# A change to a kernel

A Trainium2 kernel in Tile. Each change is traced through the code before it is run; then its result is given, and at the end why.

## The inputs

From the reference program:

~~~python
D_MODEL = 1024
BATCH = 1
SEQ = 1024
DEPTH = 1
D_MIX = D_MODEL
D_A = D_MIX // 2
D_B = D_MIX - D_A
HEAD_DIM = 64
N_GROUPS_A = D_A // HEAD_DIM
N_GROUPS_B = D_B // HEAD_DIM
K_SHORT = 3
K_CONFORMER = 31
K_FFN = 3
D_FF = 2816
D_IN = 3 * D_A + 2 * D_B
RMS_EPS = 1e-6
LN_EPS = 1e-5
kernel_name = "hybrid_shortconv_conformer_convffn_block"
_drawn_inputs = setup_inputs
def setup_inputs(seed: int = 0) -> dict:
    key = jax.random.key(seed)
    ks = jax.random.split(key, 16)
    f32 = jnp.float32
    def nrm(k, shape, scale):
        return jax.random.normal(k, shape, f32) * scale
    return {
        "x": jax.random.normal(ks[0], (BATCH, SEQ, D_MODEL), f32),
        "norm_mix_g": 1.0 + nrm(ks[1], (DEPTH, D_MODEL), 0.05),
        "w_in": nrm(ks[2], (DEPTH, D_MODEL, D_IN), D_MODEL ** -0.5),
        "conv_a_w": nrm(ks[3], (DEPTH, K_SHORT, D_A), K_SHORT ** -0.5),
        "conv_b_w": nrm(ks[4], (DEPTH, K_CONFORMER, D_B), K_CONFORMER ** -0.5),
        "conv_b_b": nrm(ks[5], (DEPTH, D_B), 0.02),
        "ln_b_g": 1.0 + nrm(ks[6], (DEPTH, D_B), 0.05),
        "ln_b_b": nrm(ks[7], (DEPTH, D_B), 0.02),
        "w_out": nrm(ks[8], (DEPTH, D_MIX, D_MODEL), D_MIX ** -0.5),
        "norm_ffn_g": 1.0 + nrm(ks[9], (DEPTH, D_MODEL), 0.05),
        "w_gate": nrm(ks[10], (DEPTH, D_MODEL, D_FF), D_MODEL ** -0.5),
        "w_up": nrm(ks[11], (DEPTH, D_MODEL, D_FF), D_MODEL ** -0.5),
        "conv_ffn_w": nrm(ks[12], (DEPTH, K_FFN, D_FF), K_FFN ** -0.5),
        "w_down": nrm(ks[13], (DEPTH, D_FF, D_MODEL), D_FF ** -0.5),
        "norm_final_g": 1.0 + nrm(ks[14], (D_MODEL,), 0.05),
    }
def setup_inputs(seed=0):
    import zlib
    import numpy as np
    out = dict(_drawn_inputs(seed))
    spreads = {}
    factors = {'conv_b_b': 4.19, 'ln_b_b': 7.642}
    for name, (base, spread) in spreads.items():
        noise = np.random.default_rng([zlib.crc32(name.encode()), seed]).standard_normal(out[name].shape)
        drawn = base * np.exp(spread * noise) if base else spread * noise
        out[name] = __import__('jax').numpy.asarray(drawn.astype(out[name].dtype))
    for name, factor in factors.items():
        out[name] = (out[name] * factor).astype(out[name].dtype)
    return out
~~~

## The kernel

This version passes the check below. Parts that the changes do not touch are left out, as marked.

~~~python
from contextlib import ExitStack
import concourse.bass as bass
import concourse.tile as tile
from concourse import mybir
from concourse._compat import with_exitstack
F32 = mybir.dt.float32
F32R = mybir.dt.float32r
AF = mybir.ActivationFunctionType
ALU = mybir.AluOpType
PSUM = bass.MemoryType.PSUM
P = 128
S = 1024
H = 512
D = 1024
KD = D // P
D_A = 512
NJ = D_A // P
NCT = 2560 // P
NF = 2816 // P
KC = 31
RMS_EPS = 1e-6
# ... lines 22 to 28 stand in the diff
WB, TB, NWU = 4, 5, 8
UW = S + 2 * UPAD
G_MIX, G_FFN, G_FIN = 0, 8, 16
W_A = 24
W_B = W_A + 3 * NJ
B_B = W_B + KC * NJ
LN_G = B_B + NJ
LN_B = LN_G + NJ
W_F = LN_B + NJ
NCONST = W_F + 3 * NF
@with_exitstack
def block_kernel(ctx: ExitStack, tc, xT, win01, win, wout, wgate, wup, wdown, consts, outT):
    nc = tc.nc
    def open_pool(name, bufs, side="left", **kw):
        return tc.alloc_tile_pool(name=name, bufs=bufs, side=side, reuse_waits="tile", **kw)
    cpool = open_pool("const", 1)
    apool = open_pool("arena", 1)
# ... lines 46 to 58 stand in the diff
    eps_r = cpool.tile([P, 1], F32, name="eps_r")
    eps_l = cpool.tile([P, 1], F32, name="eps_l")
    R = [apool.tile([P, 8, H], F32R, name=f"r{i}") for i in range(6)]
    u = ucp.tile([P, NJ * UW], F32, name="u")
    c = ucp.tile([P, NJ * S], F32, name="c")
    rr = rrp.tile([P, 2 * S], F32, name="rr")
    h1 = [(R[0], R[1]), (R[2], R[3])]
    yA = [R[4], R[5]]
    yB = [R[0], R[1]]
    xs = [c.rearrange("p (k t) -> p k t", t=H), u[:, : 8 * H].rearrange("p (k t) -> p k t", t=H)]
    ub = [u[:, i * UW : i * UW + S] for i in range(NJ)]
    cb = [c[:, i * S : i * S + S] for i in range(NJ)]
    xr = ub[:2] + cb + ub[2:]
    r1, rsq = rr[:, :S], rr[:, S:]
    r2 = r1
    def f32(ap):
        return ap.bitcast(F32)
    def pool(out, a, b, op):
        nc.gpsimd.tensor_tensor(out=out, in0=a, in1=b, op=op)
    def minus(eng, out, a, b):
        eng.tensor_tensor(out=out, in0=a, in1=b, op=ALU.subtract)
    def col(i):
        return cst[:, i : i + 1]
    def half(ap, h):
        return ap[h] if isinstance(ap, list) else ap[:, h * H : h * H + H]
    def scratch(name):
        return tmp.tile([P, S], F32, tag="t", name=name)
    def psum():
        return [ps.tile([P, H], F32, tag="mm", name="mm") for _ in range(2)]
    def urgent():
        return tc.high_priority(offset=3000)
    order = []
    for j in range(NJ):
        order += [("in", 16 + j), ("in", 12 + j)]
    for j in range(NJ):
        order += [("in", j), ("in", 8 + j), ("in", 4 + j)]
    N_IN = len(order)
    order += 2 * [("out", dt) for dt in range(KD)]
    N_OUT = len(order)
    def w_src(key):
        return (win if key[0] == "in" else wout)[key[1]]
    def hilo():
        return [wspl.tile([P, D], F32R, tag=t, name=t) for t in ("whi", "wlo")]
    def load_raw(p, tag, src, n=D):
        t = p.tile([P, n], F32, tag=tag, name=tag)
        nc.sync.dma_start(t, src)
        return t
    def split(y, hi, lo, lo_eng):
        nc.scalar.activation(hi, y, AF.Copy)
        minus(lo_eng, lo, y, f32(hi))
    prepped = {}
    def prep(idx):
        raw = load_raw(wraw, "raw", w_src(order[idx]))
        hi, lo = hilo()
        split(raw, hi, lo, nc.gpsimd if idx >= 6 else nc.vector)
        prepped[idx] = tuple(t.rearrange("p (k m) -> p k m", m=P) for t in (hi, lo))
    nprep = [0]
    def get(idx, ahead=2):
        while nprep[0] <= min(idx + ahead, len(order) - 1):
            prep(nprep[0])
            nprep[0] += 1
        return prepped[idx]
    def mm3(out, whi, wlo, hi, lo, first, last):
        nc.tensor.matmul(out, whi, hi, start=first, stop=False)
        nc.tensor.matmul(out, whi, lo, start=False, stop=False)
        nc.tensor.matmul(out, wlo, hi, start=False, stop=last)
    def mm_half(pt, w, acts, h):
        for k in range(KD):
            mm3(half(pt, h), w[0][:, k, :], w[1][:, k, :], *acts(h, k), k == 0, k == KD - 1)
    def mm_both(outs, ws, acts, hook=None):
        n = len(ws)
        for k, (wh, wl) in enumerate(ws):
            a = [acts(h, k) for h in range(2)]
            for w, z, s0, s1 in ((wh, 0, k == 0, False), (wh, 1, False, False), (wl, 0, False, k == n - 1)):
                for h in range(2):
                    nc.tensor.matmul(outs[h], w, a[h][z], start=s0, stop=s1)
            if hook:
                hook(k)
    def mm_tile(idx, acts, hook=None):
        whi, wlo = get(idx)
        pt = psum()
        mm_both(pt, [(whi[:, k, :], wlo[:, k, :]) for k in range(KD)], acts, hook)
        return pt
    def total_parts(a, eng):
        st = stp.tile([P, S], F32R, tag="st", name="st")
        hi, lo = st[:, :H], st[:, H:]
        nc.scalar.activation(hi, a, AF.Copy)
        minus(eng, lo, a, f32(hi))
        return hi, lo
    def total_of(hi, lo):
        m = psm.tile([P, H], F32, tag="sm", name="total")
# ... lines 150 to 152 left out
    def total(a, eng):
        return total_of(*total_parts(a, eng))
# ... lines 155 to 157 left out
    def a1(h, k):
# ... lines 159 to 163 left out
    nc.vector.memset(R[5][:, 0, :].bitcast(F32), 1.0)
    wu = psm.tile([P, H], F32, tag="sm", name="wu")
    for _ in range(NWU):
        nc.tensor.matmul(wu, ones_r, R[5][:, 0, :], start=True, stop=True)
    warm = cpool.tile([P, 1], F32, name="warm")
    nc.scalar.activation(warm, eps_r, AF.Sqrt)
    def load_h1(h, k):
        hi, lo = h1[h]
        x = xs[h][:, k, :]
        nc.scalar.activation(hi[:, k, :], x, AF.Copy, scale=col(G_MIX + k))
        nc.vector.scalar_tensor_tensor(lo[:, k, :], x, col(G_MIX + k), f32(hi[:, k, :]), ALU.mult, ALU.subtract)
    acc1 = [accp.tile([P, H], F32, tag=f"acc{h}", name=f"acc1{h}") for h in range(2)]
    def sq_h1(h, k):
# ... lines 177 to 179 left out
        else:
            sq = scratch("sq")
            nc.scalar.activation(sq[:, :H], x, AF.Square)
            eng = nc.gpsimd if h == 0 or k < 3 else nc.vector
            eng.tensor_tensor(out=acc1[h], in0=acc1[h], in1=sq[:, :H], op=ALU.add)
    def stat_h1(h):
        r = half(r1, h)
        std = scratch("std")[:, :H]
        rstd(total(acc1[h], nc.vector), std, r, eps_r, D)
        pool(half(rsq, h), r, r, ALU.mult)
    w01 = []
    for i in range(2):
        w01.append([wspl.tile([P, D], F32R, tag=t, name=f"{t}{i}").rearrange("p (k m) -> p k m", m=P) for t in ("whi", "wlo")])
    nprep[0] = 2
    raw01 = rr.rearrange("p (k i m) -> p k i m", i=2, m=P)
    def load_w01(a, b):
        nc.scalar.dma_start(raw01[:, a:b], win01[:, a:b])
    def split_w01(a, b):
        for i, (hi, lo) in enumerate(w01):
# ... lines 199 to 213 left out
    with tc.manual_schedule(engines={nc.tensor.engine}):
        for h in range(2):
            for k in range(KD):
# ... lines 217 to 221 left out
                for wz, xz in ((0, 0), (0, 1), (1, 0)):
                    for pt, w in zip((pg, pv), w01):
                        nc.tensor.matmul(pt[h], w[wz][:, k, :], a1(h, k)[xz], start=k + wz + xz == 0, stop=k == KD - 1 and wz == 1)
                sq_h1(h, k)
                if h == 1 and k == 3:
                    with urgent():
                        stat_h1(0)
        def late_stat(k):
            if k == 5:
                with urgent():
                    stat_h1(1)
        pg1 = mm_tile(2, a1, late_stat)
    def uj(j, a, n):
        return u[:, j * UW + a : j * UW + a + n]
    def b_tile(j, pg, pv):
        t = scratch(f"g{j}")
        with urgent():
            for h in range(2):
                g, r = half(t, h), half(r1, h)
# ... lines 241 to 244 left out
    for j in range(NJ):
        nc.gpsimd.memset(uj(j, 0, UPAD), 0.0)
        nc.gpsimd.memset(uj(j, UPAD + S, UPAD), 0.0)
    def conv_b(j, h, dve=True):
        fin = half(cb[j], h)
        acc = psm.tile([P, H], F32, tag="sm", name="cv") if dve else fin
        for k in range(KC):
            src = uj(j, UPAD + h * H + k - KC // 2, H)
            w = col(W_B + j * KC + k)
            if k == 0:
                nc.scalar.activation(acc, src, AF.Identity, scale=w, bias=col(B_B + j))
            elif not dve:
                t = accp.tile([P, H], F32, tag=f"acc{k % 2}", name="tap")
                nc.scalar.activation(t, src, AF.Copy, scale=w)
                pool(acc, acc, t, ALU.add)
            else:
                nc.vector.scalar_tensor_tensor(fin if k == KC - 1 else acc, src, w, acc, ALU.mult, ALU.add)
# ... lines 262 to 266 left out
                if next(g, 0) == 0:
                    gens.remove(g)
    def late():
        return tc.high_priority(offset=-LATE)
    LATE = 1200
    for j in range(NJ):
        if j:
            pg = pg1 if j == 1 else mm_tile(2 * j, a1)
            pv = mm_tile(2 * j + 1, a1)
        b_tile(j, pg, pv)
        with late():
            if j == 0:
                run(conv_b(0, 0), conv_b(0, 1))
            if j == 2:
                run(conv_b(1, 0), conv_b(2, 0))
            if j == 3:
                run(conv_b(3, 0), conv_b(2, 1))
                run(conv_b(3, 1))
            if j == 1:
                run(conv_b(1, 1, False))
    for j in range(NJ):
        base = 2 * NJ + 3 * j
        ph = mm_tile(base, a1)
        m = scratch(f"m{j}")
        y = scratch(f"y{j}")
        with urgent():
            for h in range(2):
                nc.scalar.activation(half(m, h), ph[h], AF.Copy)
        pc = mm_tile(base + 1, a1)
        with urgent():
            for h in range(2):
                nc.vector.tensor_tensor(out=half(m, h), in0=pc[h], in1=half(m, h), op=ALU.mult)
            pool(m, m, rsq, ALU.mult)
            nc.scalar.activation(y, m, AF.Copy, scale=col(W_A + 3 * j + 1))
            nc.vector.scalar_tensor_tensor(y[:, 1:], m[:, : S - 1], col(W_A + 3 * j), y[:, 1:], ALU.mult, ALU.add)
            nc.vector.scalar_tensor_tensor(y[:, : S - 1], m[:, 1:], col(W_A + 3 * j + 2), y[:, : S - 1], ALU.mult, ALU.add)
            pool(y, y, r1, ALU.mult)
        pb = mm_tile(base + 2, a1)
        with urgent():
            for h in range(2):
                nc.vector.tensor_tensor(out=half(y, h), in0=pb[h], in1=half(y, h), op=ALU.mult)
                split(half(y, h), yA[h][:, j, :], yA[h][:, NJ + j, :], nc.gpsimd)
    def layernorm(h):
        cc = [half(cb[j], h) for j in range(NJ)]
        s, std = half(ub[2 * h], 0), half(ub[2 * h], 1)
        q, r = half(ub[2 * h + 1], 0), half(ub[2 * h + 1], 1)
        nc.vector.tensor_tensor(out=s, in0=cc[0], in1=cc[1], op=ALU.add)
        nc.vector.tensor_tensor(out=s, in0=s, in1=cc[2], op=ALU.add)
        nc.vector.tensor_tensor(out=s, in0=s, in1=cc[3], op=ALU.add)
        m = total(s, nc.vector)
        for j in range(NJ):
            nc.vector.scalar_tensor_tensor(cc[j], m, -1.0 / D_A, cc[j], ALU.mult, ALU.add)
            nc.scalar.activation(q if j == 0 else s, cc[j], AF.Square)
            if j:
                nc.vector.tensor_tensor(out=q, in0=q, in1=s, op=ALU.add)
        rstd(total(q, nc.vector), std, r, eps_l, D_A)
        for j in range(NJ):
            nc.vector.tensor_tensor(out=cc[j], in0=cc[j], in1=r, op=ALU.mult)
            nc.scalar.activation(cc[j], cc[j], AF.Silu, scale=col(LN_G + j), bias=col(LN_B + j))
            split(cc[j], yB[h][:, j, :], yB[h][:, NJ + j, :], nc.vector)
    def y_of(h, k):
        t, j = (yA, k) if k < NJ else (yB, k - NJ)
        return t[h][:, j, :], t[h][:, NJ + j, :]
    def out_mm(pt, e, w, h, ks):
        for k in ks:
            mm3(half(pt, e), w[0][:, k, :], w[1][:, k, :], *y_of(h, k), k == 0, k == KD - 1)
    x2d = dpool.tile([KD, P, S], F32, name="x2d")
    yd = {o: dpool.tile([P, NCH * PPC, H], F32, name=f"yd{o}") for o in OPS}
    ytail = dpool.tile([NTAIL, P, S], F32, name="ytail")
    def out_done(pt, dt, h, acc):
        x = half(xr[dt], h)
        with urgent():
            nc.vector.tensor_tensor(out=x, in0=half(pt, dt % 2), in1=x, op=ALU.add)
        nc.sync.dma_start(x2d[dt, :, h * H : h * H + H], x)
        if dt == 0:
            nc.scalar.activation(acc, x, AF.Square)
        else:
            sq = scratch("sq")
            nc.scalar.activation(sq[:, :H], x, AF.Square)
            if h == 0:
# ... lines 347 to 353 stand in the diff
        for d in ds:
            nc.vector.scalar_tensor_tensor(blk(d, h), blk(d, h), col(G_FFN + d), half(r2, h), ALU.mult, ALU.mult)
    def to_op(o, d0, h):
        for i in range(4):
            split(blk(d0 + i, h), xop[o][:, i, :], xop[o][:, 4 + i, :], nc.vector)
    def diff(d0, d1, dst, eng):
        for i in range(4):
            (da, ha), (db, hb), (dd, hd) = d0, d1, dst
            eng.tensor_tensor(out=blk(dd + i, hd), in0=blk(da + i, ha), in1=blk(db + i, hb), op=ALU.subtract)
    def stat_r2(h, acc):
        std = scratch("std")[:, :H]
        rstd(total(acc, nc.vector), std, half(r2, h), eps_r, D)
    HEAD = 4
    accs2 = [accp.tile([P, H], F32, tag=f"acc{h}", name=f"acc2{h}") for h in range(2)]
    for h in range(2):
        pts, ws = {}, {}
        def start(dt):
            ws[dt] = get(N_IN + 8 * h + dt, 0 if h == 0 and dt < HEAD else 2)
            if dt % 2 == 0:
                pts[dt // 2] = psum()
        head = HEAD if h == 0 else 0
        for dt in range(head):
            start(dt)
            out_mm(pts[dt // 2], dt % 2, ws[dt], h, range(NJ - 1))
        if h == 0:
            with urgent():
                layernorm(0)
            layernorm(1)
        for dt in range(KD):
            nc.sync.dma_start(half(xr[dt], h), xT[h, :, dt])
            if dt >= head:
                start(dt)
            out_mm(pts[dt // 2], dt % 2, ws[dt], h, range(NJ - 1 if dt < head else 0, KD))
            out_done(pts[dt // 2], dt, h, accs2[h])
            if h == 1 and dt == 1:
                stat_r2(0, accs2[0])
                norm_x(0, range(KD))
                to_op("B11", 0, 0)
                to_op("B21", 4, 0)
    def g_job(f):
        raw = load_raw(wraw, "raw", wgate[f])
        hl = hilo()
# ... lines 396 to 458 stand in the diff
                x = self.x(o, k)
                for wz, xz in ((0, 0), (0, 1), (1, 0)):
# ... lines 461 to 508 stand in the diff
    def ff_done(f, g, v):
        cc = tt()
        w = W_F + 3 * f
        nc.scalar.activation(cc, g, AF.Copy, scale=col(w + 1))
        nc.vector.scalar_tensor_tensor(cc[:, 1:], g[:, : S - 1], col(w), cc[:, 1:], ALU.mult, ALU.add)
        nc.vector.scalar_tensor_tensor(cc[:, : S - 1], g[:, 1:], col(w + 2), cc[:, : S - 1], ALU.mult, ALU.add)
        nc.scalar.activation(cc, cc, AF.Silu)
        nc.vector.tensor_tensor(out=cc, in0=v, in1=cc, op=ALU.mult)
        if f >= NF - NTAIL:
            nc.sync.dma_start(ytail[f - (NF - NTAIL)], cc)
            return
        ys[f] = cc
        if f % 2 == 0:
            return
        ye, yo, t12, t34 = ys.pop(f - 1), ys.pop(f), tt(), tt()
        pool(half(t12, 0), half(ye, 1), half(ye, 0), ALU.subtract)
        pool(half(t12, 1), half(yo, 1), half(t12, 0), ALU.subtract)
        pool(half(t34, 0), half(yo, 1), half(ye, 1), ALU.subtract)
# ... lines 527 to 587 stand in the diff
        for e in range(2):
            nc.sync.dma_start(
# ... lines 590 to 658 stand in the diff
            tw[d] = parts(sl, 0, NTAIL)
# ... lines 660 to 672 stand in the diff
    def scale(d, h):
        x = half(xf[d], h)
        nc.scalar.activation(x, x, AF.Copy, scale=col(G_FIN + d))
    def done(b, d, h):
        x = half(xf[d], h)
        nc.vector.tensor_tensor(out=x, in0=b, in1=x, op=ALU.add)
        sq = scr("sq")[:, :H] if d else accs[h]
        nc.scalar.activation(sq, x, AF.Square)
        if d:
            nc.vector.tensor_tensor(out=accs[h], in0=accs[h], in1=sq, op=ALU.add)
    def fin(d, h, a, b, eng):
        x = xf[d][:, h * H + a : h * H + b]
        eng.tensor_tensor(out=x, in0=x, in1=rf[:, h * H + a : h * H + b], op=ALU.mult)
# ... lines 686 to 697 stand in the diff
            b = bank("y")
            tail_mm(b, d, 1)
            if d == 1:
                m0 = total3(*hp)
            done(b, d, 1)
            scale(d, 1)
            if d == 0:
                hp = total3_parts(accs[0])
            if d == 1:
                std = scr("std")[:, :H]
                nc.scalar.activation(std, m0, AF.Sqrt, bias=eps_r, scale=1.0 / D)
            if d == 2:
                nc.vector.reciprocal(rf[:, :H], std)
                for dd in range(KD):
                    fin(dd, 0, 0, H, nc.gpsimd)
                    if dd % 2:
                        store(dd // 2, 0, 0, H)
        last = bank("y")
        tail_mm(last, KD - 1, 1)
        x = half(xf[KD - 1], 1)
        sq, std = scr("sq")[:, :H], scr("std")[:, :H]
        ms = []
        for a, b in PIECES:
            nc.vector.tensor_tensor(out=x[:, a:b], in0=last[:, a:b], in1=x[:, a:b], op=ALU.add)
            nc.vector.tensor_tensor(out=sq[:, a:b], in0=x[:, a:b], in1=x[:, a:b], op=ALU.mult)
            m = bank("total")
            nc.tensor.matmul(m[:, a:b], ones, accs[1][:, a:b], start=True, stop=False)
            nc.tensor.matmul(m[:, a:b], ones, sq[:, a:b], start=False, stop=True)
            ms.append(m)
        for (a, b), m in zip(PIECES, ms):
            nc.scalar.activation(std[:, a:b], m[:, a:b], AF.Sqrt, bias=eps_r, scale=1.0 / D)
            if a == 0:
                scale(KD - 1, 1)
            nc.vector.reciprocal(rf[:, H + a : H + b], std[:, a:b])
            for d0, eng in ((0, nc.vector), (4, nc.gpsimd)):
                for d in range(d0, d0 + 4):
# ... lines 734 to 740 stand in the diff
    import concourse.bacc as bacc
    from concourse.bass_utils import run_bass_kernel_spmd
    a = {k: np.asarray(v) for k, v in inputs.items()}
    def cols(w, n):
        return w.reshape(KD, P, n, P).transpose(2, 1, 0, 3).reshape(n, P, D)
    def per(v, n):
        return v.reshape(n, P).T
    def taps(w, n):
        return w.reshape(-1, n, P).transpose(2, 1, 0).reshape(P, -1)
    win = cols(a["w_in"][0], NCT)
    arrays = {
        "xT": a["x"][0].T.reshape(KD, P, 2, H).transpose(2, 1, 0, 3),
        "win01": win[[16, 12]].reshape(2, P, KD, P).transpose(1, 2, 0, 3),
        "win": win,
        "wout": cols(a["w_out"][0], KD),
        "wgate": cols(a["w_gate"][0], NF),
        "wup": cols(a["w_up"][0], NF),
        "wdown": a["w_down"][0].reshape(NF, P, KD, P).transpose(2, 1, 0, 3),
        "consts": np.concatenate(
            [
                per(a["norm_mix_g"][0], KD),
                per(a["norm_ffn_g"][0], KD),
                per(a["norm_final_g"], KD),
                taps(a["conv_a_w"][0], NJ),
                taps(a["conv_b_w"][0], NJ),
                per(a["conv_b_b"][0], NJ),
                per(a["ln_b_g"][0], NJ),
                per(a["ln_b_b"][0], NJ),
                taps(a["conv_ffn_w"][0], NF),
            ],
            axis=1,
        ),
    }
    arrays = {k: np.ascontiguousarray(v) for k, v in arrays.items()}
    nc = bacc.Bacc("TRN2", target_bir_lowering=False, num_devices=1)
    args = [nc.dram_tensor(k, v.shape, F32, kind="ExternalInput").ap() for k, v in arrays.items()]
    out = nc.dram_tensor("outT", (KD, P, S), F32, kind="ExternalOutput").ap()
    with tile.TileContext(nc, schedule_with_timeline_sim=True) as tc:
        block_kernel(tc, *args, out)
    r = run_bass_kernel_spmd(nc, [arrays], core_ids=[0])
    y = r.results[0]["outT"].reshape(D, S).T
    return np.ascontiguousarray(y)[None]
~~~

## The check

Each version is built for the chip and then run in the instruction-level simulator with its race detector on. The run must end, and the outputs must be finite and agree with the reference within bounds. A version can fail by a data race, a semaphore race, a deadlock, NaN or inf, wrong values, a read of memory that it has not written, or a refusal by the build. The simulator fills memory that was never written with NaN and refuses most reads of bytes that still belong to an earlier tile. Tile gives a tile its slot at its first write; tiles of one tag take their slots in the order in which the code first writes them, while other ready work may be reordered; a deadlock over slots is found when the kernel is built. The race detector takes semaphore waits and drains, with what follows from them, as order. Queue order serves between TensorE's matmuls and transposes, except in the row-tile case below; on another engine it does not order a compute instruction's write after an earlier compute instruction's read, whatever the distance. It also counts as data races, when nothing orders them, two engines on one PSUM bank and 32-partition quadrant, reads included; two matmuls from different row tiles of one tiling mode into one bank and quadrant; and two Pool instructions in which different Q7 cores both read or both write the same 16 partitions, the cores being counted from each operand's start partition. A wait on an engine's compute instruction covers its earlier compute instructions. Most reads of SBUF or PSUM bytes last written under another tensor's name are refused, padding included.

## Change 1, to the kernel above

~~~diff
--- before.py
+++ after.py
@@ -22,7 +22,7 @@
 LN_EPS = 1e-5
 NCH, PPC = 3, 3
 NTAIL = NF - 2 * NCH * PPC
-NHEAD = 3
+NHEAD = 4
 UPAD = 16
 PIECES = [(0, 192), (192, 384), (384, 512)]
 OPS = ("B11", "B21", "T1", "T2", "T4", "T3", "B22")
@@ -46,13 +46,13 @@
     wraw = open_pool("wraw", 2)
     wspl = open_pool("wspl", WB)
     dpool = tc.alloc_tile_pool(name="dram", bufs=1, space=bass.MemoryType.DRAM)
+    ps = open_pool("ps", 6, space=PSUM)
+    psm = open_pool("psm", 2, space=PSUM)
     ucp = open_pool("uc", 1, side="right")
+    rrp = open_pool("rr", 1, side="right")
     tmp = open_pool("tmp", TB)
     accp = open_pool("accp", 1)
     stp = open_pool("stp", 1)
-    rrp = open_pool("rr", 1)
-    ps = open_pool("ps", 6, space=PSUM)
-    psm = open_pool("psm", 2, space=PSUM)
     cst = cpool.tile([P, NCONST], F32, name="cst")
     ones = cpool.tile([P, P], F32, name="ones")
     ones_r = cpool.tile([P, P], F32R, name="ones_r")
@@ -347,7 +347,7 @@
                 pool(acc, acc, sq[:, :H], ALU.add)
             else:
                 nc.vector.tensor_tensor(out=acc, in0=acc, in1=sq[:, :H], op=ALU.add)
-    xop = {"B11": R[2], "B21": R[3], "T1": R[0], "T2": R[4], "T4": R[1], "T3": R[5]}
+    xop = {"B11": R[2], "B21": R[3], "T1": R[0], "T4": R[4], "T3": R[1], "B22": R[5]}
     def blk(d, h):
         return half(xr[d], h)
     def norm_x(h, ds):
@@ -396,63 +396,45 @@
         split(raw, *hl, nc.vector)
         return raw, hl
     gj = {f: g_job(f) for f in range(NHEAD)}
-    with urgent():
-        stat_r2(1, accs2[1])
-        norm_x(1, range(4))
-        diff((0, 1), (0, 0), (0, 0), nc.vector)
-        to_op("T1", 0, 0)
-        norm_x(1, range(4, KD))
-    for p in (psm, ps, rrp, stp, accp, tmp):
-        p.release()
-    pf = open_pool("pf", 8, space=PSUM)
-    xo6 = open_pool("xo6", 1)
-    wsum = open_pool("wsum", 2)
-    rup = open_pool("rup", 1)
-    cpy = open_pool("cpy", 2)
-    xop["B22"] = xo6.tile([P, 8, H], F32R, name="xb22")
-    with urgent():
-        diff((4, 1), (0, 0), (0, 0), nc.vector)
-        to_op("T2", 0, 0)
-        diff((0, 0), (4, 0), (4, 0), nc.gpsimd)
-        diff((4, 1), (0, 1), (0, 1), nc.gpsimd)
-        to_op("T4", 4, 0)
-        to_op("T3", 0, 1)
-        to_op("B22", 4, 1)
-    ucp.release()
-    tp = open_pool("t", 6, side="right")
-    a22p = open_pool("a22", 2, side="right")
     def parts(hl, a, n):
         return [t[:, a : a + n * P].rearrange("p (k m) -> p k m", m=P) for t in hl]
     def g_parts(hl, n):
         return {"A11": parts(hl, 0, n), "A12": parts(hl, n * P, n)}
-    def s_job(n, g, v, sums, apool22):
-        w = n * P
-        s12 = sums.tile([P, 2 * w], F32, tag="s", name="s12")
-        s34 = sums.tile([P, 2 * w], F32, tag="s", name="s34")
-        pool(s12[:, :w], v[:, :w], v[:, w : 2 * w], ALU.add)
-        pool(s12[:, w:], s12[:, :w], g[:, :w], ALU.subtract)
-        pool(s34[:, :w], g[:, :w], v[:, :w], ALU.subtract)
-        pool(s34[:, w:], g[:, w : 2 * w], s12[:, w:], ALU.subtract)
-        h12 = [t[:, : 2 * w] for t in hilo()]
-        split(s12, *h12, nc.vector)
-        h22 = [apool22.tile([P, w], F32R, tag=t, name=t) for t in ("ahi", "alo")]
-        split(v[:, w : 2 * w], *h22, nc.vector)
-        h34 = [t[:, : 2 * w] for t in hilo()]
-        split(s34, *h34, nc.vector)
-        return {
-            "S1": parts(h12, 0, n), "S2": parts(h12, w, n), "S3": parts(h34, 0, n), "S4": parts(h34, w, n),
-            "A22": parts(h22, 0, n),
-        }
+    class Sums:
+        def __init__(self, n, eng=None):
+            self.n, self.w, self.eng = n, n * P, eng or nc.gpsimd
+        def sum_of(self, a, b, op):
+            t = wsum.tile([P, H], F32, tag="s", name="s")[:, : self.w]
+            self.eng.tensor_tensor(out=t, in0=a, in1=b, op=op)
+            return t
+        def first(self, g, v):
+            w, h12 = self.w, hilo()
+            s1 = self.sum_of(v[:, :w], v[:, w : 2 * w], ALU.add)
+            self.s2 = self.sum_of(s1, g[:, :w], ALU.subtract)
+            for i, s in enumerate((s1, self.s2)):
+                split(s, *[t[:, i * w : i * w + w] for t in h12], nc.vector)
+            return {"S1": parts(h12, 0, self.n), "S2": parts(h12, w, self.n)}
+        def second(self, g, v, pool22=None):
+            w = self.w
+            h22 = [pool22.tile([P, H], F32R, tag=t, name=t) for t in ("ahi", "alo")] if pool22 else hilo()
+            split(v[:, w : 2 * w], *[t[:, :w] for t in h22], nc.vector)
+            h34 = hilo()
+            s4 = self.sum_of(g[:, w : 2 * w], self.s2, ALU.subtract)
+            s3 = self.sum_of(g[:, :w], v[:, :w], ALU.subtract)
+            for i, s in enumerate((s3, s4)):
+                split(s, *[t[:, i * w : i * w + w] for t in h34], nc.vector)
+            return {"A22": parts(h22, 0, self.n), "S3": parts(h34, 0, self.n), "S4": parts(h34, w, self.n)}
     def bank(name):
-        return pf.tile([P, H], F32, tag="b", name=name)
-    def copy_of(b, name, p):
-        t = p.tile([P, H], F32, tag="c", name=name)
+        return ps.tile([P, H], F32, tag="mm", name=name)
+    def bank2(name):
+        return psm.tile([P, H], F32, tag="sm", name=name)
+    def copy_of(b, name):
+        t = cpy.tile([P, H], F32, tag="c", name=name)
         nc.scalar.activation(t, b, AF.Copy)
         return t
     class Pair:
-        def __init__(self, n, x, emit, done, cp):
-            self.n, self.x, self.emit, self.done, self.cp = n, x, emit, done, cp
-            self.w = {}
+        def __init__(self, n, x):
+            self.n, self.x, self.w = n, x, {}
         def mul(self, out, s, o, first=True):
             w, n = self.w[s], self.n
             for k in range(n):
@@ -461,48 +443,40 @@
                     nc.tensor.matmul(
                         out, w[wz][:, k, :], x[xz], start=first and k + wz + xz == 0,
                         stop=k == n - 1 and wz == 1, skip_group_check=not first)
-        def m1(self):
+        def m1(self, copy=True):
             self.a = bank("a")
             self.mul(self.a, "A11", "B11")
+            if copy:
+                with urgent():
+                    self.after1()
+        def m2(self):
+            self.b = bank2("b")
+            self.mul(self.b, "A12", "B21")
             with urgent():
-                self.a0 = copy_of(self.a, "a0", self.cp)
-        def m2(self):
-            b = bank("b")
-            self.mul(b, "A12", "B21")
-            with urgent():
-                self.emit(0, 0, self.a0, b, ALU.add)
+                self.after2()
         def m5(self):
             self.c = bank("c")
             self.mul(self.c, "S1", "T1")
-        def rest(self):
+            with urgent():
+                self.after5()
+        def m6(self):
             self.mul(self.a, "S2", "T2", False)
             with urgent():
-                self.a1 = copy_of(self.a, "a1", self.cp)
-            d = bank("d")
-            self.mul(d, "A22", "T4")
+                self.after6()
+        def m4(self):
+            self.d = bank2("d")
+            self.mul(self.d, "A22", "T4")
+            with urgent():
+                self.after4()
+        def m7(self):
             self.mul(self.a, "S3", "T3", False)
             with urgent():
-                a2 = copy_of(self.a, "a2", self.cp)
-                self.emit(1, 1, a2, self.c, ALU.add)
-                self.emit(1, 0, a2, d, ALU.subtract)
+                self.after7()
         def m3(self):
             self.mul(self.c, "S4", "B22", False)
             with urgent():
-                self.emit(0, 1, self.a1, self.c, ALU.add)
+                self.after3()
             self.done()
-    pending = []
-    def flush():
-        if pending:
-            pending.pop().m3()
-    def step(p, begun=False):
-        if not begun:
-            p.m1()
-        flush()
-        if not begun:
-            p.m2()
-            p.m5()
-        p.rest()
-        pending.append(p)
     ys = {}
     def tt():
         return tp.tile([P, S], F32, tag="t", name="t")
@@ -527,61 +501,148 @@
         pool(half(t34, 1), half(t12, 1), half(yo, 0), ALU.subtract)
         for o, t, h in (("B11", ye, 0), ("B21", yo, 0), ("T1", t12, 0), ("T2", t12, 1), ("T3", t34, 0), ("T4", t34, 1), ("B22", yo, 1)):
             nc.sync.dma_start(yd[o][:, f // 2, :], half(t, h))
-    def ff_pair(f):
-        gv = {}
-        def emit(m, h, a, b, op):
-            if m not in gv:
-                gv[m] = tt()
-            nc.vector.tensor_tensor(out=half(gv[m], h), in0=a, in1=b, op=op)
-        p = Pair(4, lambda o, k: (xop[o][:, k, :], xop[o][:, 4 + k, :]), emit, lambda: ff_done(f, gv[0], gv[1]), cpy)
-        return p
-    def ff_sums(f, raw=None):
-        if raw is None:
-            raw = load_raw(wraw, "raw", wgate[f])
-        return s_job(4, raw, load_raw(rup, "up", wup[f]), wsum, a22p)
-    fp = [ff_pair(f) for f in range(NF)]
+    class Ffn(Pair):
+        def __init__(self, f):
+            super().__init__(4, lambda o, k: (xop[o][:, k, :], xop[o][:, 4 + k, :]))
+            self.f, self.g, self.v, self.held = f, None, None, f < NHEAD
+        def add(self, out, a, b, op=ALU.add):
+            nc.vector.tensor_tensor(out=out, in0=a, in1=b, op=op)
+        def after1(self):
+            self.a0 = copy_of(self.a, "a0")
+        def after2(self):
+            if self.held:
+                self.add(self.a0, self.a0, self.b)
+            else:
+                self.g = tt()
+                self.add(half(self.g, 0), self.a0, self.b)
+        def after5(self):
+            pass
+        def after6(self):
+            self.a1 = copy_of(self.a, "a1")
+        def after4(self):
+            pass
+        def after7(self):
+            if self.held:
+                self.g = tt()
+                nc.scalar.activation(half(self.g, 0), self.a0, AF.Copy)
+            a2 = copy_of(self.a, "a2")
+            self.v = tt()
+            self.add(half(self.v, 1), a2, self.c)
+            self.add(half(self.v, 0), a2, self.d, ALU.subtract)
+        def after3(self):
+            self.add(half(self.g, 1), self.a1, self.c)
+        def done(self):
+            ff_done(self.f, self.g, self.v)
+    fp = [Ffn(f) for f in range(NF)]
     for f in range(NHEAD):
         fp[f].w.update(g_parts(gj[f][1], 4))
+    def raw_g(f):
+        return load_raw(wraw, "raw", wgate[f])
+    def raw_u(f):
+        return load_raw(rup, "up", wup[f])
+    def ff_sums(f, raw):
+        up, s = raw_u(f), Sums(4)
+        fp[f].w.update(s.first(raw, up))
+        fp[f].w.update(s.second(raw, up, a22p))
     def ff_prep(f):
         raw, hl = g_job(f)
         fp[f].w.update(g_parts(hl, 4))
-        fp[f].w.update(ff_sums(f, raw))
-    for f in range(NHEAD):
-        fp[f].m1()
-        fp[f].m2()
-    for f in range(2):
-        fp[f].w.update(ff_sums(f))
-        fp[f].m5()
+        ff_sums(f, raw)
+    V = nc.vector
+    both = {nc.tensor.engine, V.engine}
+    with tc.manual_schedule(engines=both):
+        fp[0].m1(copy=False)
+        with urgent():
+            stat_r2(1, accs2[1])
+            norm_x(1, range(4))
+            diff((0, 1), (0, 0), (0, 0), V)
+            to_op("T1", 0, 0)
+    for p in (stp, accp, tmp):
+        p.release()
+    wsum = open_pool("wsum", 3)
+    rup = open_pool("rup", 1)
+    cpy = open_pool("cpy", 5)
+    with tc.manual_schedule(engines=both):
+        with urgent():
+            fp[0].after1()
+        fp[0].m2()
+        fp[1].m1()
+        fp[1].m2()
+        sums = [Sums(4, V), Sums(4, V)]
+        rg = [raw_g(0), raw_g(1)]
+        for f in range(2):
+            fp[f].w.update(sums[f].first(rg[f], raw_u(f)))
+        with urgent():
+            norm_x(1, range(4, KD))
+            diff((4, 1), (0, 0), (0, 0), V)
+    rrp.release()
+    xo6 = open_pool("xo6", 1)
+    xop["T2"] = xo6.tile([P, 8, H], F32R, name="xt2")
+    with tc.manual_schedule(engines=both):
+        with urgent():
+            to_op("T2", 0, 0)
+        for f in range(2, NHEAD):
+            fp[f].m1()
+            fp[f].m2()
+        for f in range(2):
+            fp[f].m5()
+        fp[0].w.update(sums[0].second(rg[0], raw_u(0)))
+        with urgent():
+            diff((0, 0), (4, 0), (4, 0), V)
+            to_op("T4", 4, 0)
+            diff((4, 1), (0, 1), (0, 1), V)
+            to_op("T3", 0, 1)
+        fp[0].m6()
+        fp[0].m4()
+        fp[1].w.update(sums[1].second(rg[1], raw_u(1)))
+        with urgent():
+            to_op("B22", 4, 1)
+    ucp.release()
+    a22p = open_pool("a22", 2, side="right")
+    tp = open_pool("t", 6, side="right")
     with tc.manual_schedule(engines={nc.tensor.engine}):
-        for f in range(NF):
-            if f == 1:
-                fp[2].w.update(ff_sums(2))
-            if f + 1 < NF and f + 1 >= NHEAD:
-                ff_prep(f + 1)
-            if f == 2:
-                flush()
-                fp[f].m5()
-            step(fp[f], f < NHEAD)
-        flush()
-    for p in (a22p, tp, cpy, rup, wsum, xo6):
-        p.release()
+        ff_sums(2, raw_g(2))
+        fp[0].m7()
+        fp[1].m6()
+        fp[1].m4()
+        fp[0].m3()
+        fp[1].m7()
+        for f in range(2, NF):
+            p = fp[f]
+            if f + 1 < NF:
+                if f + 1 < NHEAD:
+                    ff_sums(f + 1, raw_g(f + 1))
+                else:
+                    ff_prep(f + 1)
+            if f < NHEAD:
+                p.m5()
+                fp[f - 1].m3()
+            else:
+                p.m1()
+                fp[f - 1].m3()
+                p.m2()
+                p.m5()
+            p.m6()
+            p.m4()
+            p.m7()
+        fp[-1].m3()
+    xo6.release()
+    tp.release()
     xrp = open_pool("xr", 1, side="right")
     xd = [xrp.tile([P, 2, S], F32, name=f"xd{i}") for i in range(4)]
-    dsum = open_pool("dsum", 2)
-    d22 = open_pool("d22", 2)
-    dcp = open_pool("dcp", 3)
-    ysp = open_pool("ys", 2)
-    drp = open_pool("drp", 1)
+    ysp = open_pool("ys", 4)
     W3 = PPC * P
     rblocks = [R[i][:, j, :] for i in (2, 3, 0, 4, 1, 5) for j in range(8)]
     def xblock(o, k, z):
         return rblocks[OPS.index(o) * 2 * PPC + z * PPC + k]
+    def stage(src):
+        t = ysp.tile([P, H], F32, tag="ys", name="ys")
+        nc.sync.dma_start(t, src)
+        return t
     def load_ops(ch, ops):
         for o in ops:
-            t = ysp.tile([P, PPC, H], F32, tag="ys", name="ys")
-            nc.sync.dma_start(t, yd[o][:, ch * PPC : ch * PPC + PPC, :])
             for k in range(PPC):
-                split(t[:, k, :], xblock(o, k, 0), xblock(o, k, 1), nc.vector)
+                split(stage(yd[o][:, ch * PPC + k, :]), xblock(o, k, 0), xblock(o, k, 1), nc.vector)
     def load_d(p, tag, d, ch):
         t = p.tile([P, 2 * W3], F32, tag=tag, name=tag)
         f0 = 2 * PPC * ch
@@ -590,69 +651,85 @@
                 t[:, e * W3 : e * W3 + W3].rearrange("p (f m) -> p f m", m=P),
                 wdown[d, :, f0 : f0 + 2 * PPC].rearrange("p (f e) m -> p e f m", e=2)[:, e])
         return t
-    def down_prep(ch, dp):
-        raw = load_d(wraw, "raw", 2 * dp, ch)
-        hl = [t[:, : 2 * W3] for t in hilo()]
-        split(raw, *hl, nc.vector)
-        w = g_parts(hl, PPC)
-        w.update(s_job(PPC, raw, load_d(drp, "dr", 2 * dp + 1, ch), dsum, d22))
-        return w
-    def down_pair(dp, w):
-        def emit(m, h, a, b, op):
-            x = half(xd[dp][:, m, :], h)
-            pool(x, x, a, ALU.add)
-            nc.vector.tensor_tensor(out=x, in0=x, in1=b, op=op)
-        p = Pair(PPC, lambda o, k: (xblock(o, k, 0), xblock(o, k, 1)), emit, lambda: None, dcp)
-        p.w = w
-        return p
-    steps = [(ch, dp) for ch in range(NCH) for dp in range(4)]
+    class Down(Pair):
+        def __init__(self, ch, dp):
+            super().__init__(PPC, lambda o, k: (xblock(o, k, 0), xblock(o, k, 1)))
+            self.ch, self.dp = ch, dp
+        def prep1(self):
+            self.raw = load_d(wraw, "raw", 2 * self.dp, self.ch)
+            hl = [t[:, : 2 * W3] for t in hilo()]
+            split(self.raw, *hl, nc.vector)
+            self.w.update(g_parts(hl, PPC))
+        def prep2(self):
+            v, s = load_d(rup, "up", 2 * self.dp + 1, self.ch), Sums(PPC)
+            self.w.update(s.first(self.raw, v))
+            self.w.update(s.second(self.raw, v, a22p))
+        def out(self, m, h):
+            return half(xd[self.dp][:, m, :], h)
+        def add(self, m, h, b, op=ALU.add):
+            nc.vector.tensor_tensor(out=self.out(m, h), in0=self.out(m, h), in1=b, op=op)
+        def add_copy(self, m, h, t):
+            pool(self.out(m, h), self.out(m, h), t, ALU.add)
+        def after1(self):
+            self.add_copy(0, 0, copy_of(self.a, "a0"))
+        def after2(self):
+            self.add(0, 0, self.b)
+        def after5(self):
+            self.add(1, 1, self.c)
+        def after6(self):
+            self.add(0, 1, self.a)
+        def after4(self):
+            self.add(1, 0, self.d, ALU.subtract)
+        def after7(self):
+            a2 = copy_of(self.a, "a2")
+            self.add_copy(1, 1, a2)
+            self.add_copy(1, 0, a2)
+        def after3(self):
+            self.add(0, 1, self.c)
+        def done(self):
+            pass
+    couples = [[Down(ch, 2 * i + e) for e in range(2)] for ch in range(NCH) for i in range(2)]
+    def down_prep(i):
+        for p in couples[i]:
+            p.prep1()
+        for p in couples[i]:
+            p.prep2()
     with tc.manual_schedule(engines={nc.tensor.engine}):
         load_ops(0, OPS)
-        dw = {steps[0]: down_prep(*steps[0])}
-        for i, (ch, dp) in enumerate(steps):
+        down_prep(0)
+        for i, pair in enumerate(couples):
+            ch = pair[0].ch
             if ch == 0:
-                for e in range(2):
-                    nc.sync.dma_start(xd[dp][:, e, :], x2d[2 * dp + e])
-            if i + 1 < len(steps):
-                dw[steps[i + 1]] = down_prep(*steps[i + 1])
-            p = down_pair(dp, dw[ch, dp])
-            p.m1()
-            flush()
-            if dp == 0 and ch:
+                for p in pair:
+                    for e in range(2):
+                        nc.sync.dma_start(xd[p.dp][:, e, :], x2d[2 * p.dp + e])
+            for p in pair:
+                p.m1()
+            if i:
+                for p in couples[i - 1]:
+                    p.m3()
+            if ch and i % 2 == 0:
                 load_ops(ch, OPS[-1:])
-            p.m2()
-            p.m5()
-            p.rest()
-            pending.append(p)
-            if dp == 3 and ch + 1 < NCH:
+            if i + 1 < len(couples):
+                down_prep(i + 1)
+            for step in ("m2", "m5", "m6", "m4", "m7"):
+                for p in pair:
+                    getattr(p, step)()
+            if i % 2 and ch + 1 < NCH:
                 load_ops(ch + 1, OPS[:-1])
-        flush()
-    for p in (drp, ysp, dcp, d22, dsum):
-        p.release()
-    tq = open_pool("tq", 4)
-    acc3 = open_pool("acc3", 1)
-    st3 = open_pool("st3", 1)
-    yst = open_pool("yst", 2)
-    xf = [xd[d // 2][:, d % 2, :] for d in range(KD)]
-    rf = acc3.tile([P, S], F32, name="rf")
     free = rblocks[42:] + rblocks[:10]
     def yblock(h, i, z):
         return free[h * 8 + 2 * i + z]
-    for h in range(2):
+    def load_tail(h):
         for i in range(NTAIL):
-            t = yst.tile([P, H], F32, tag="y", name="y")
-            nc.sync.dma_start(t, ytail[i, :, h * H : h * H + H])
-            split(t, yblock(h, i, 0), yblock(h, i, 1), nc.vector)
-    def scr(name):
-        return tq.tile([P, S], F32, tag="t", name=name)
+            split(stage(ytail[i, :, h * H : h * H + H]), yblock(h, i, 0), yblock(h, i, 1), nc.vector)
     tw = {}
     def tail_prep(dp):
+        hl = hilo()
         for e in range(2):
             d = 2 * dp + e
             raw = wraw.tile([P, NTAIL * P], F32, tag="raw", name="rawt")
             nc.sync.dma_start(raw.rearrange("p (f m) -> p f m", m=P), wdown[d, :, NF - NTAIL :])
-            if e == 0:
-                hl = hilo()
             a = e * NTAIL * P
             sl = [t[:, a : a + NTAIL * P] for t in hl]
             split(raw, *sl, nc.vector)
@@ -660,13 +737,32 @@
     def tail_mm(b, d, h):
         for i in range(NTAIL):
             mm3(b, tw[d][0][:, i, :], tw[d][1][:, i, :], yblock(h, i, 0), yblock(h, i, 1), i == 0, i == NTAIL - 1)
+    load_tail(0)
+    tail_prep(0)
+    b0 = []
+    with tc.manual_schedule(engines={nc.tensor.engine}):
+        for d in range(2):
+            b0.append(bank("y"))
+            tail_mm(b0[d], d, 0)
+        for p in couples[-1]:
+            p.m3()
+    load_tail(1)
+    for p in (ysp, cpy, rup, wsum):
+        p.release()
+    tq = open_pool("tq", 4)
+    acc3 = open_pool("acc3", 1)
+    st3 = open_pool("st3", 1)
+    xf = [xd[d // 2][:, d % 2, :] for d in range(KD)]
+    rf = acc3.tile([P, S], F32, name="rf")
+    def scr(name):
+        return tq.tile([P, S], F32, tag="t", name=name)
     accs = [acc3.tile([P, H], F32, name=f"acc3{h}") for h in range(2)]
     def total3_parts(a):
         st = st3.tile([P, S], F32R, tag="st", name="st")
         split(a, st[:, :H], st[:, H:], nc.vector)
         return st[:, :H], st[:, H:]
     def total3(hi, lo):
-        m = bank("total")
+        m = bank2("total")
         nc.tensor.matmul(m, ones_r, hi, start=True, stop=False)
         nc.tensor.matmul(m, ones_r, lo, start=False, stop=True)
         return m
@@ -686,12 +782,14 @@
     def store(dp, h, a, b):
         src = xd[dp][:, :, h * H + a : h * H + b]
         nc.sync.dma_start(outT[2 * dp : 2 * dp + 2, :, h * H + a : h * H + b].rearrange("k p t -> p k t"), src)
-    for dp in range(4):
-        tail_prep(dp)
-        for d in (2 * dp, 2 * dp + 1):
-            b = bank("y")
-            tail_mm(b, d, 0)
-            done(b, d, 0)
+    with tc.manual_schedule(engines={nc.tensor.engine}):
+        for d in range(KD):
+            if d >= 2:
+                if d % 2 == 0:
+                    tail_prep(d // 2)
+                b0.append(bank("y"))
+                tail_mm(b0[d], d, 0)
+            done(b0[d], d, 0)
             scale(d, 0)
     with tc.manual_schedule(engines={e.engine for e in (nc.tensor, nc.vector, nc.scalar, nc.gpsimd)}):
         for d in range(KD - 1):
@@ -734,7 +832,7 @@
                     fin(d, 1, a, b, eng)
                 for dp in (d0 // 2, d0 // 2 + 1):
                     store(dp, 1, a, b)
-    for p in (yst, st3, acc3, tq, xrp, pf, dpool, wspl, wraw, apool, cpool):
+    for p in (st3, acc3, tq, xrp, a22p, psm, ps, dpool, wspl, wraw, apool, cpool):
         p.release()
 def kernel(**inputs):
     import numpy as np
~~~

### Trace

**Step 1, hunks in order.**
- `NHEAD` 3→4; pools `ps`/`psm` open earlier and now live to the end (6+2 banks); `rrp` moves to the right side.
- `xop`: T4→R4, T3→R1, B22→R5; T2 moves to the later `xo6`.
- `s_job` becomes `Sums` (`wsum` tag "s", one [P,H] tile per sum); `bank`/`bank2` use tags "mm"/"sm"; `Pair` splits into m1..m7.
- `Ffn` adds `held`; three blocks put TensorE and VectorE in manual order; `rrp`, `xo6`, `ucp`, `a22p`, `tp` are opened or released between them or after the last.
- `Down` works in couples; staging is [P,H] through `ysp`; tail matmuls for d=0,1 go before the last m3; final releases change.

**Step 2, pool stack and space.** Left releases: `(stp, accp, tmp)`, later `xo6`, then `(ysp, cpy, rup, wsum)`, then `(st3, acc3, tq)`, each last-in first-out. Right: `rrp` above `ucp`; then `a22p`, `tp`; `tp` goes, `xrp` takes its place; the end releases `xrp, a22p`. PSUM closes `psm, ps`. The order holds.

Bytes beyond const, arena, wraw and wspl, which do not change:
- first phase: ucp 33280 + rr 8192 + tmp 20480 + accp 4096 + stp 4096 = 70144, as in the passing version;
- second: ucp 33280 + wsum 6144 + rup 4096 + cpy 10240 + xo6 16384 = 70144;
- with rr still open and no xo6: 61952;
- main loop: 36864 left + a22 8192 + t 24576 = 69632;
- down: 20480 + ysp 8192 + a22 8192 + xr 32768 = 69632;
- end: tq 16384 + acc3 8192 + st3 4096 + 40960 = 69632.

None exceeds the sum that already fitted.

**Step 3, does a release come before a last use?** `stat_r2(1)` is the last user of accp, stp and tmp, and stands before their release. `norm_x(1, range(4, KD))` reads `half(r2, 1)`, in rr, and precedes `rrp.release()`. The last `blk` read is `to_op("B22", 4, 1)`, before `ucp.release()`. T2 is last read by m6 of f=21, before `xo6.release()`. Each new occupant follows.

**Step 4, operand values.** The diff order is (0,1)-(0,0)→T1; (4,1)-T1→T2 in (0,0); (0,0)-(4,0)→T4; (4,1)-(0,1)→T3; B22 last from the untouched (4,1). `to_op` for each precedes the overwrite of its block: T1 before T2's diff. The sums are S1=v0+v1, S2=S1-g0, S4=g1-S2, S3=g0-v0, the old formulas. Ffn: a0+b; a1=a after S2·T2; a2 after S3·T3; C11=a2+c and C10=a2-d before m3 adds S4·B22 to c; C01=a1+c. For held pairs `self.add(self.a0, self.a0, self.b)` is later copied to `half(self.g, 0)`. Down adds the same terms one at a time: (0,1) gets a at m6 and c at m3; (1,1) gets c at m5 and a2 at m7. The results agree.

**Step 5, PSUM.** "mm" in the head: a0, a1, a2, a3, c0, c1 is exactly six. The next, c2, comes after `fp[0].m7()` and `fp[0].m3()` free a0 and c0. "sm": total, b0, b1, b2, b3, d0, d1. b2 needs `after2` of f=0, in VectorE's earlier block; d0 needs b2 read, which precedes `second(0)` on VectorE; d1 needs b3 read. At f=4 the live ones are a4, c3, then c4. In a couple: two a, two old c, then two new c after `m3`. A restart with `first` clears `has_written` for a whole bank, as the Trainium skill's PSUM page says; a and c are separate banks, so the open sum in a survives.

**Step 6, do the four wspl slots jam?** gj0..gj3 fill them. `first(0)` takes gj0's after fp0.m2; `first(1)` gj1's after fp1.m2. `second(0)`: h22 takes gj2's after fp2.m2, h34 gj3's after fp3.m2; those matmuls need none of VectorE's later work. `second(1)`: h22 takes h12_0's after fp0.m5/m6, h34 takes h22_0's after fp0.m4. fp0.m6 needs T2, fp0.m4 needs T4, both earlier on VectorE. Then h12_2 waits for fp1.m6, h34_2 for fp1.m4 or fp0.m3; those TensorE steps need nothing from `ff_sums(2)`. Trip 4: gj5 takes h34_3's slot after fp3.m3, h12_5 gj4's, h34_5 h12_4's. A couple has six tiles: gA, gB beside two old h34; h12_A, h34_A after the old m3; h12_B, h34_B after m2A, m2B. The tail needs four, freed with the last m3 placed before d=2. No cycle appears.

**Step 7, wsum with three slots, VectorE in order.** s1_0, s2_0, s1_1, then s2_1 in s1_0's slot after its split. `second(0)` writes s4_0 while s2_0 and s2_1 live. A fixed rotation would hand it s2_0's slot, which it reads: a cycle. Slots are allocated from the free pool, and s1_1's is free once its split is done, earlier in VectorE's order. s3_0 then takes s2_0's slot, read for the last time by s4_0. `second(1)`: s4_1 waits for the splits of s3_0 and s4_0, earlier again. This closes on the free pool, and is the tightest spot.

**Step 8, cpy, tp, rup, raw.** cpy: a0_0..a0_3 and a1_0 make five. `after7` of f=0 first copies a0_0 into g, freeing it for a2_0. a1_1 then takes a2_0's after the two v adds, which need c0 and d0, already computed. fp1.m7 waits for a1_1 without a return edge. tp: g0, v0, cc0, g1, v1, cc1, t12, t34; g0 and v0 are free after cc0. rup's single tile is reloaded for each use: `first` reads it once, `second` loads again. raw: rg0 and rg1 hold both until s3_0 and s3_1; `raw_g(2)` follows. In couples raw_A and raw_B are held to prep2, and the next pair follows.

**Step 9, down and tail bytes.** `load_ops(ch, OPS[-1:])` overwrites B22 after the prior couple's m3; the other ops load after m7 of the odd couple. Tail h=0 uses blocks 42..47, 0, 1; the pending m3 reads B22 at 36..41. h=1 uses 2..9, finished operands. Tiles of [P,H] with w=384 are read only in columns written. `load_d` fills 768 columns of "up".

**Step 10, engine legality.** `add_copy` on Pool takes `copy_of` tiles, in SBUF; PSUM operands go to VectorE or ScalarE, at most one as an input per instruction. The final phase holds `last` and three "total" banks, within six.

**Step 11, weighing.** No fault was followed to a failure. The riskiest new access is s4_0 in `self.sum_of(g[:, w : 2 * w], self.s2, ALU.subtract)`, closed by the split loop in `first` freeing s1_1. The remaining doubt is a slot deadlock in the two-engine manual order. The forecast is a pass.

Verdict before the run: it passes the check (chance of passing: 77 in 100).

### Result

The version passed the check. It also gave the right result on a Trainium2 chip.

## Why change 1 passed

A near version deadlocked:

~~~text
DeadlockException: Deadlock detected!
Tile a2_2904 (needed by I-2905, InstActivation from kernel.py::433) is waiting for a slot of tag 'c' of pool 'cpy' (bufs=5); all of that tag's slots are held by a0_2582, a0_2611, a0_2692, a0_2721, a1_2815.
Tile up_3101 (needed by I-3102, InstDMACopy from kernel.py::104) is waiting for a slot of tag 'up' (without tag= or offset=, a tile's tag is its name) of pool 'rup' (bufs=1); all of that tag's slots are held by up_2978.
Tile raw_3205 (needed by I-3206, InstDMACopy from kernel.py::104) is waiting for a slot of tag 'raw' (without tag= or offset=, a tile's tag is its name) of pool 'wraw' (bufs=2); all of that tag's slots are held by raw_2976, raw_3095.
[cut]
~~~

From that version to this one:

~~~diff
--- before.py
+++ after.py
@@ -523,11 +523,11 @@
             pass
         def after7(self):
+            if self.held:
+                self.g = tt()
+                nc.scalar.activation(half(self.g, 0), self.a0, AF.Copy)
             a2 = copy_of(self.a, "a2")
             self.v = tt()
             self.add(half(self.v, 1), a2, self.c)
             self.add(half(self.v, 0), a2, self.d, ALU.subtract)
-            if self.held:
-                self.g = tt()
-                nc.scalar.activation(half(self.g, 0), self.a0, AF.Copy)
         def after3(self):
             self.add(half(self.g, 1), self.a1, self.c)
~~~

The tightest spot is tag "c" of `cpy = open_pool("cpy", 5)`. With `NHEAD = 4`, each of the first four `Ffn` objects is `held`: no `tp` tile exists yet, so the sum stays in place by `self.add(self.a0, self.a0, self.b)`. Four a0 tiles and the a1 of `fp[0].m6()` therefore fill all five slots before `fp[0].m7()`.

In `after7`, `nc.scalar.activation(half(self.g, 0), self.a0, AF.Copy)` now stands before `a2 = copy_of(self.a, "a2")`. The copy into g is the last read of the first a0, so its slot is released and a2 can take it.

The near version had these two in the opposite order. Its message says a2_2904 waits for tag 'c' with bufs=5, held by a0_2582, a0_2611, a0_2692, a0_2721 and a1_2815. The first a0 could be given up only after the copy into g. That copy is on ScalarE, which is not in manual order there, but it is the first write of g, and g shares tag "t" of `tp` with v, whose first write came earlier in that code and reads a2. So a2 waited for a0, a0 for g, g for v and v for a2; the a1 is given up only after `after3`, later still. The "up" and "raw" waits in the message are likely consequences.

The rule comes from the text of the check and the message: a tile takes its slot at its first write, and a slot returns only after its tile's last access.

The trace in hindsight. The forecast was right. Step 8 decided it: it counted a0_0 to a0_3 and a1_0 as five, and closed the wait for a2 on the copy into g, which is the line that the near version had misplaced. Step 11 ranked another place riskiest, the `wsum` slot of s4_0.

Step 8 is false in "rup's single tile is reloaded for each use: `first` reads it once, `second` loads again". That holds for f = 0 and 1 only; in `ff_sums` one `raw_u(f)` serves both `first` and `second`. The verdict does not change.

The result settles the doubt of step 11 about a slot deadlock in the two-engine order, and the run on a chip was right as well.

To carry over. When a change holds more tiles of one tag across a phase, count the tiles still live at the next first write of that tag, and check that the last read that frees one does not itself wait for that write, as it did in the near version through the first writes of tag "t".
